# A change to a kernel

A Trainium2 kernel in Tile. Each change is traced through the code before it is run; then its result is given, and at the end why.

## The inputs

From the reference program:

~~~python
D_MODEL = 1024
BATCH = 1
SEQ = 256
DEPTH = 1
PLE_DIM = 256
D_POOL = 512
POOL_WINDOWS = (2, 4, 8, 16)
N_POOL_GROUPS = len(POOL_WINDOWS)
POOL_GROUP = D_POOL // N_POOL_GROUPS
D_ATTN = D_MODEL - D_POOL
N_HEADS = 8
HEAD_DIM = D_ATTN // N_HEADS
MOBA_BLOCK = 256
MOBA_TOPK = 3
Q_CHUNK = 32
NUM_BUCKETS = 32
MAX_DISTANCE = 128
D_FF = 2816
CONV_WIDTH = 3
EPS = 1e-6
D_IN = D_POOL + 3 * D_ATTN
DEPTH_2 = 2
N_MEM = 256
N_MIXERS = 3
HEAD_DIM_2 = 64
MIX_HEADS = 12
MIX_WIDTH = MIX_HEADS * HEAD_DIM_2
XA_HEADS = 4
XA_WIDTH = XA_HEADS * HEAD_DIM_2
OUT_IN = MIX_WIDTH + XA_WIDTH
ROPE_THETA = 500000.0
ROT_DIM = HEAD_DIM_2 // 4
LN_EPS = 1e-5
RMS_EPS = 1e-6
DEEPNORM_ALPHA = (2.0 * DEPTH_2) ** 0.25
DEEPNORM_BETA = (8.0 * DEPTH_2) ** -0.25
NSA_KV_HEADS = 4
NSA_GROUP = MIX_HEADS // NSA_KV_HEADS
NSA_KV_WIDTH = NSA_KV_HEADS * HEAD_DIM_2
CMP_LEN = 32
CMP_STRIDE = 16
CMP_HIDDEN = 128
SEL_BLOCK = 64
SEL_TOPK = 16
WINDOW = 512
NSA_QBLOCK = 32
MLA_Q_RANK = 256
def setup_inputs(seed=0):
    out = dict(first_inputs(seed))
    for name, value in second_inputs(seed + 1).items():
        if name != "x":
            out[name + "_2"] = value
    return out
def setup_inputs(seed=0):
    import zlib
    import numpy as np
    out = dict(_drawn_inputs(seed))
    spreads = {}
    factors = {'conv_b': 3.584,
     'nsa_cmp_pe_2': 6.227,
     'mla_q_norm_2': 8.0,
     'mla_kv_norm_2': 8.0,
     'moe_b_grp_2': 6.314,
     'moe_b_exp_2': 8.0}
    for name, (base, spread) in spreads.items():
        noise = np.random.default_rng([zlib.crc32(name.encode()), seed]).standard_normal(out[name].shape)
        drawn = base * np.exp(spread * noise) if base else spread * noise
        out[name] = __import__('jax').numpy.asarray(drawn.astype(out[name].dtype))
    for name, factor in factors.items():
        out[name] = (out[name] * factor).astype(out[name].dtype)
    return out
~~~

## The kernel

This version passes the check below. Parts that the changes do not touch are left out, as marked.

~~~python
import math
from contextlib import ExitStack
import numpy as np
import concourse.bass as bass
import concourse.tile as tile
from concourse import mybir
from concourse.bass import ds
F32 = mybir.dt.float32
F32R = mybir.dt.float32r
BF = mybir.dt.bfloat16
I32 = mybir.dt.int32
AF = mybir.ActivationFunctionType
OP = mybir.AluOpType
AX = mybir.AxisListType
S = 256
# ... lines 16 to 20 left out
def _columns(parts):
    at, c = {}, 0
    for name, a in parts:
        at[name] = (c, c + a.shape[1])
        c += a.shape[1]
    return at, np.ascontiguousarray(np.concatenate([a for _, a in parts], 1).astype(np.float32))
# ... lines 27 to 31 left out
def _constants():
    p = np.arange(128)
    causal = np.where(p[None, :] <= p[:, None], 0.0, NEG)
    before = (p[:, None] < p[None, :]).astype(np.float32)
# ... lines 36 to 63 left out
    slots = np.broadcast_to(np.arange(CAP, dtype=np.float32)[None, :], (128, CAP))
    at, blob = _columns([
        ("ident", np.eye(128)), ("causal", causal), ("before", before), ("perm", perm), ("inv_n", inv_n),
        ("sgn_n", sgn_n), ("rot_n", rot_n), ("inv_m", inv_m), ("sgn_m", sgn_m), ("cmp01", cmp01.reshape(128, 32)),
        ("cmpneg", cmpneg.reshape(128, 32)), ("head6", head6), ("tie", tie), ("fix", fix), ("slots", slots)])
    d = 255 - np.arange(384)
    buckets = np.zeros((33, 384), np.float32)
    buckets[_rel_bucket(d), np.arange(384)] = (d >= 0)
    buckets[32] = np.where(d >= 0, 0.0, NEG)
    return at, blob, buckets
# ... lines 74 to 76 left out
def _layout(i):
# ... lines 78 to 80 left out
    for l in range(2):
        rb[:20, l] = np.concatenate([f("moe_b_grp_2")[l], f("moe_b_exp_2")[l]])
        w = np.concatenate([f("moe_w_grp_2")[l], f("moe_w_exp_2")[l]], 1)
        rw.append(w.reshape(8, 128, 20).transpose(1, 0, 2).reshape(128, 160))
    pe = f("nsa_cmp_pe_2")[0].reshape(2, 16, 128).transpose(2, 0, 1).reshape(128, 32)
    at, vecs = _columns([
        ("g_mix_pre", _cols(f("g_mix_pre"), 8)), ("g_ffn_pre", _cols(f("g_ffn_pre"), 8)),
        ("pool_scale", _cols(f("pool_scale"), 4)), ("conv_w", _cols(f("conv_w"), 66)), ("conv_b", _cols(f("conv_b"), 22)),
        ("ln_g", _cols(f("ln_g_2"), 32)), ("ln_b", _cols(f("ln_b_2"), 32)), ("q_norm", _cols(f("mla_q_norm_2"), 2)),
        ("kv_norm", _cols(f("mla_kv_norm_2"), 1)), ("rb", rb), ("pe", pe), ("rw", np.concatenate(rw, 1)),
        ("w2", f("nsa_cmp_w2_2")[0].transpose(1, 0, 2).reshape(128, 128))])
    a = {
        "cblob": CBLOB, "buckets": BUCKETS, "vecs": vecs,
        "x": f("x")[0], "xT": f("x")[0].T, "pT": f("p")[0, 0].T, "memT": f("mem_2")[0].T,
        "positions": f("positions_2").astype(np.int32), "rel_bias": f("rel_bias"),
        "rows": np.concatenate([f("g_mix_post"), f("g_ffn_post"), f("ln_g_2").reshape(4, D), f("ln_b_2").reshape(4, D)], 0),
        "w_in": f("w_in")[0], "w_pool": f("w_pool")[0], "w_out": f("w_out")[0], "w_up": f("w_up")[0],
        "w_down": f("w_down")[0], "w_ple": f("w_ple")[0], "w_ple_gate": f("w_ple_gate")[0],
        "nsa_w_in": f("nsa_w_in_2")[0], "cmp_w1": f("nsa_cmp_w1_2")[0], "mla_w_in": f("mla_w_in_2")[0],
        "mla_w_uq": f("mla_w_uq_2")[0], "mla_w_ukv": f("mla_w_ukv_2")[0], "mem_w_kv": f("mem_w_kv_2"),
        "w_out2": f("w_out_2"), "moe_w_gate": f("moe_w_gate_2"), "moe_w_up": f("moe_w_up_2"),
        "moe_w_down": f("moe_w_down_2"),
    }
    return {k: np.ascontiguousarray(v) for k, v in a.items()}, at
ROW = {"g_mix_post": 0, "g_ffn_post": 1}
class K:
    def __init__(self, es, tc, A, vat, dbg):
# ... lines 108 to 127 stand in the diff
        return t
    def chunk(self, w, r0, nr, c0, ncol):
        return self.load(w[r0:r0 + nr, c0:c0 + ncol].rearrange("(k p) f -> p k f", p=128), [128, nr // 128, ncol])
    def c(self, name):
        a, b = CAT[name]
        return self.cst[:, a:b]
    def v(self, name, i=None, n=1):
        a, b = self.vat[name]
        return self.vecs[:, a:b] if i is None else self.vecs[:, a + i:a + i + n]
    def split(self, src, view=None, n=1024):
        nc = self.nc
        hi = self.ws.tile([128, n], F32R, name="whi", tag="whi")
        lo = self.ws.tile([128, n], F32R, name="wlo", tag="wlo")
        h, l = (hi, lo) if view is None else (view(hi), view(lo))
        nc.scalar.copy(h, src)
        nc.vector.tensor_sub(l, src, h)
        return h, l
    def mm3(self, out, lhs, rhs, start, stop):
        mm = self.nc.tensor.matmul
        mm(out, lhs[0], rhs[0], start=start, stop=False)
        mm(out, lhs[0], rhs[1], start=False, stop=False)
        mm(out, lhs[1], rhs[0], start=False, stop=stop)
    def rsqrt(self, v, n):
        nc = self.nc
        i = self.small.tile([128, n], I32, name="rs_i")
        t = self.small.tile([128, n], F32, name="rs_t")
        r = self.small.tile([128, n], F32, name="rs_r")
# ... lines 155 to 157 left out
        for _ in range(3):
# ... lines 159 to 167 left out
    def rms_r(self, ss, n, dim, eps):
        m = self.small.tile([128, n], F32, name="ms")
# ... lines 170 to 181 left out
    def row_bcast(self, pool, row, name):
        t = pool.tile([128, D], F32, name=name)
        r = self.A["rows"][row:row + 1, :]
        self.nc.gpsimd.dma_start(t, bass.AP(tensor=r.tensor, offset=r.offset, ap=[[0, 128], [1, D]]))
        return t
    def setup(self):
        nc, A, keep = self.nc, self.A, self.keep
        self.cst = keep.tile([128, CBLOB.shape[1]], F32, name="cst")
        self.vecs = keep.tile([128, A["vecs"].shape[1]], F32, name="vecs")
        nc.gpsimd.dma_start(self.vecs, A["vecs"])
        nc.gpsimd.dma_start(self.cst, A["cblob"])
        self.ident = self.c("ident")
        self.ones = keep.tile([128, 128], F32, name="ones")
        nc.vector.memset(self.ones, 1.0)
        self.identb = keep.tile([128, 128], BF, name="identb")
        nc.vector.tensor_copy(self.identb, self.ident)
        self.causalb = keep.tile([128, 128], BF, name="causalb")
        nc.vector.tensor_copy(self.causalb, self.c("causal"))
        self.act = self.es.enter_context(self.tc.tile_pool(name="act", bufs=1))
        self.xres = self.es.enter_context(self.tc.tile_pool(name="xres", bufs=1))
    def act_tile(self):
        t = self.act.tile([128, 2, 8, S], F32R, name="actT", tag="actT")
# ... lines 204 to 210 stand in the diff
            nc.vector.scalar_tensor_tensor(P[:, :, :nk], sc, scale, bias, op0=OP.mult, op1=OP.add)
            nc.vector.tensor_reduce(nm, P[:, :, :nk], axis=AX.X, op=OP.max, negate=True)
            src, s = P[:, :, :nk], 1.0
        else:
            nc.vector.tensor_reduce(nm, sc, axis=AX.X, op=OP.max, negate=True)
            nc.vector.tensor_scalar(nm, nm, scale, None, op0=OP.mult)
            src, s = sc, scale
        for i in range(2):
            nc.scalar.activation(P[:, i, :nk], src[:, i], AF.Exp, bias=nm[:, i:i + 1], scale=s,
                                 accum_out=sm[:, i:i + 1])
        nc.vector.reciprocal(sm, sm)
        if coef is not None:
            nc.vector.tensor_mul(sm, sm, coef)
        for i in range(2):
            nc.vector.tensor_scalar(P[:, i, :nk], P[:, i, :nk], sm[:, i:i + 1], None, op0=OP.mult)
        return P
    def prob_t(self, P, nkt, PT, slot):
        nc = self.nc
        p = self.ps()
        for i in range(2):
            for kt in range(nkt):
                c = (i * nkt + kt) * 128
                nc.tensor.transpose(p[:, c:c + 128], P[:, i, kt * 128:(kt + 1) * 128], self.ident)
# ... lines 234 to 237 left out
            nc.scalar.copy(PT[:, :, slot(0):slot(0) + 2], pv)
        else:
            nc.scalar.copy(PT[:, :, slot(0)], pv[:, :, 0])
            nc.vector.tensor_copy(PT[:, :, slot(1)], pv[:, :, 1])
    def mixT_out(self, p, j, dst):
        self.nc.scalar.copy(dst[0][:, j], p[:, :S])
        self.nc.vector.tensor_sub(dst[1][:, j], p[:, :S], dst[0][:, j])
    def block1(self):
        nc, A, tc = self.nc, self.A, self.tc
        es = ExitStack()
        self.ws = es.enter_context(tc.tile_pool(name="ws", bufs=2))
        x = self.xres.tile([128, 2, D], F32, name="x", tag="x")
        mx = ExitStack()
        pm = mx.enter_context(tc.tile_pool(name="mixer", bufs=1))
        pt = mx.enter_context(tc.tile_pool(name="mixtmp", bufs=2))
        self.aw = pt
# ... lines 254 to 266 stand in the diff
        nc.vector.tensor_scalar(R, pr[:, :S], 1.0 / D, 1e-6, op0=OP.mult, op1=OP.add)
        nc.scalar.activation(R, R, AF.Sqrt)
        nc.vector.reciprocal(R, R)
        pr2 = self.ps()
        for t in range(2):
            nc.tensor.transpose(pr2[:, t * 128:(t + 1) * 128], R[:, t * 128:(t + 1) * 128], self.ident)
            nc.vector.tensor_copy(r_tok[:, t:t + 1], pr2[:, t * 128:t * 128 + 1])
        def proj(c0, evac):
            for c in range(2):
                w = self.chunk(A["w_in"], 0, D, c0 + 256 * c, 256)
                for j in range(2):
                    wv = self.split(w[:, :, j * 128:(j + 1) * 128], lambda a: a.rearrange("p (k f) -> p k f", k=8))
                    p = self.ps()
                    for k in range(8):
# ... lines 281 to 290 stand in the diff
                r = slice(64 * s, 64 * s + 64)
                nc.vector.tensor_mul(kz[r, 2 * j + s], p[r], R[r])
        proj(1024, k_evac)
        pv = [self.ps() for _ in range(2)]
        for c in range(2):
            w = self.chunk(A["w_in"], 512 * c, 512, 1536, 512)
            for kk in range(2):
                wv = self.split(w[:, 2 * kk:2 * kk + 2], lambda a: a.rearrange("p (k f) -> p k f", k=2))
                for j in range(2):
                    k = 4 * c + 2 * kk + j
                    for t in range(2):
                        ts_ = slice(t * 128, t * 128 + 128)
# ... lines 303 to 326 stand in the diff
                nk = 128 * (qt + 1)
                s = self.ps()
                sv = s.rearrange("p (i k) -> p i k", i=2)[:, :, :nk]
                nc.tensor.matmul(sv, q[:, j, qt * 128:qt * 128 + 128], kz[:, 2 * j:2 * j + 2, :nk], start=True, stop=True)
                P = self.softmax_pair(sv, nk, bias=bias[:, 2 * j:2 * j + 2, (128 - 128 * qt):], scale=0.125)
# ... lines 332 to 338 stand in the diff
            w_ = 2 << g
            cur, width = u[:, g], 1
            while width < w_:
                nxt = pt.tile([128, S], F32, name="win", tag="win")
                nc.vector.tensor_copy(nxt[:, :width], cur[:, :width])
                nc.vector.tensor_add(nxt[:, width:], cur[:, width:], cur[:, :S - width])
                cur, width = nxt, 2 * width
            f = CAT["fix"][0] + 15 * g
            nc.vector.tensor_mul(cur[:, :w_ - 1], cur[:, :w_ - 1], self.cst[:, f:f + w_ - 1])
            pl = pt.tile([128, S], F32, name="pl", tag="pl")
            nc.vector.scalar_tensor_tensor(pl, cur, 1.0 / w_, u[:, g], op0=OP.mult, op1=OP.subtract)
            pp = self.ps()
            nc.tensor.matmul(pp[:, :S], wp[:, g], pl, start=True, stop=True)
            sc = self.v("pool_scale", g)
            nc.scalar.activation(mixT[0][:, g], pp[:, :S], AF.Copy, scale=sc)
            nc.vector.scalar_tensor_tensor(mixT[1][:, g], pp[:, :S], sc, mixT[0][:, g], op0=OP.mult, op1=OP.subtract)
        self.show("mixT", mixT[0].bitcast(F32))
        nc.gpsimd.dma_start(x, A["x"].rearrange("(t p) d -> p t d", p=128))
        gpost = self.row_bcast(pm, 0, "gpost")
        Y = self.out_proj(A["w_out"], mixT)
        self.rms_residual(pt, x, Y, gpost)
        self.show("x1", x)
        mx.close()
        fx = ExitStack()
        pf = fx.enter_context(tc.tile_pool(name="ffn", bufs=1))
        pg = fx.enter_context(tc.tile_pool(name="ffntmp", bufs=2))
        xn = pf.tile([128, 2, D], F32, name="xn")
        for t in range(2):
            ss = self.small.tile([128, 1], F32, name="ss")
            nc.scalar.activation(xn[:, t], x[:, t], AF.Square, accum_out=ss)
            r = self.rms_r(ss, 1, D, 1e-6)
            nc.vector.tensor_scalar(xn[:, t], x[:, t], r, None, op0=OP.mult)
        h = self.act_tile()
        def evac(k, p):
            g = self.v("g_ffn_pre", k)
            nc.scalar.activation(h[0][:, k], p, AF.Copy, scale=g)
# ... lines 375 to 382 stand in the diff
            ah = pg.tile([128, 2, S], F32R, name="ah")
            al = pg.tile([128, 2, S], F32R, name="al")
            for j in range(2):
                ft = 2 * c + j
                pgv = []
                for w in (wg, wu):
                    wv = self.split(w[:, :, j * 128:(j + 1) * 128], lambda a: a.rearrange("p (k f) -> p k f", k=8))
                    p = self.ps()
                    for k in range(8):
                        self.mm3(p[:, :S], (wv[0][:, k], wv[1][:, k]), (h[0][:, k], h[1][:, k]), k == 0, k == 7)
                    pgv.append(p)
                pgt, pvl = pgv
                cv = pg.tile([128, S], F32, name="cv")
                nc.scalar.activation(cv, pgt[:, :S], AF.Identity, scale=self.v("conv_w", 44 + ft), bias=self.v("conv_b", ft))
                nc.vector.scalar_tensor_tensor(cv[:, 1:], pgt[:, :S - 1], self.v("conv_w", 22 + ft), cv[:, 1:], op0=OP.mult, op1=OP.add)
                nc.vector.scalar_tensor_tensor(cv[:, 2:], pgt[:, :S - 2], self.v("conv_w", ft), cv[:, 2:], op0=OP.mult, op1=OP.add)
                ge = pg.tile([128, S], F32, name="ge")
                nc.scalar.activation(ge, cv, AF.Gelu_apprx_tanh)
                nc.vector.tensor_mul(ge, ge, pvl[:, :S])
                nc.scalar.copy(ah[:, j], ge)
                nc.vector.tensor_sub(al[:, j], ge, ah[:, j])
            wd = self.chunk(A["w_down"], 256 * c, 256, 0, D)
            for j in range(2):
                wv = self.split(wd[:, j])
                for t in range(2):
                    ts_ = slice(t * 128, t * 128 + 128)
                    for n in range(2):
# ... lines 410 to 419 stand in the diff
        nc.gpsimd.dma_start(pTr, A["pT"].rearrange("(k p) t -> p k t", p=128))
        ph = pe.tile([128, 2, S], F32R, name="ph")
        pl = pe.tile([128, 2, S], F32R, name="pl")
        nc.scalar.copy(ph, pTr)
        nc.vector.tensor_sub(pl, pTr, ph)
        pw = pe.tile([128, 2, D], F32, name="pw")
        wple = self.chunk(A["w_ple"], 0, 256, 0, D)
        PW = [[self.ps() for _ in range(2)] for _ in range(2)]
        for k in range(2):
            wv = self.split(wple[:, k])
            for t in range(2):
                ts_ = slice(t * 128, t * 128 + 128)
                for n in range(2):
                    ns = slice(n * 512, n * 512 + 512)
                    self.mm3(PW[t][n], (ph[:, k, ts_], pl[:, k, ts_]), (wv[0][:, ns], wv[1][:, ns]), k == 0, k == 1)
# ... lines 435 to 437 left out
        h = self.act_tile()
# ... lines 439 to 443 left out
        for t in range(2):
            for n in range(2):
                ns = slice(n * 512, n * 512 + 512)
                sg = pe.tile([128, 512], F32, name="sg", bufs=2)
                nc.scalar.activation(sg, Z[t][n], AF.Sigmoid)
                nc.vector.tensor_mul(sg, sg, pw[:, t, ns])
                nc.vector.tensor_add(x[:, t, ns], x[:, t, ns], sg)
        self.show("x3", x)
        ex.close()
        es.close()
        return x
    def pv(self, o, PT, vs):
        mm = self.nc.tensor.matmul
        for s in range(2):
            mm(o[64 * s:64 * s + 64, :S], vs[s][:, 0], PT[:, s, 0:2], start=True, stop=False)
# ... lines 459 to 465 stand in the diff
                for kk in range(2):
                    wv = self.split(wc[:, 2 * kk:2 * kk + 2], lambda a: a.rearrange("p (k f) -> p k f", k=2))
                    for j in range(2):
                        k = 4 * c + 2 * kk + j
                        for t in range(2):
                            ts_ = slice(t * 128, t * 128 + 128)
                            self.mm3(Y[t][n], (hT[0][:, k, ts_], hT[1][:, k, ts_]), (wv[0][:, j], wv[1][:, j]), k == 0, k == 7)
        return Y
    def rms_residual(self, pool, x, Y, g):
        nc = self.nc
        for t in range(2):
            sq = pool.tile([128, 512], F32, name="rr_sq", tag="rr")
            ss = self.small.tile([128, 2], F32, name="ss2")
            for n in range(2):
                nc.scalar.activation(sq, Y[t][n], AF.Square, accum_out=ss[:, n:n + 1])
            s1 = self.small.tile([128, 1], F32, name="ss1")
            nc.vector.tensor_add(s1, ss[:, 0:1], ss[:, 1:2])
            r = self.rms_r(s1, 1, D, 1e-6)
            for n in range(2):
                ns = slice(n * 512, n * 512 + 512)
                tmp = pool.tile([128, 512], F32, name="rr_t", tag="rr")
                nc.vector.scalar_tensor_tensor(tmp, Y[t][n], r, g[:, ns], op0=OP.mult, op1=OP.mult)
                nc.vector.tensor_add(x[:, t, ns], x[:, t, ns], tmp)
    def rope_tables(self):
        nc, A, keep = self.nc, self.A, self.keep
# ... lines 491 to 494 left out
        with self.tc.tile_pool(name="rope", bufs=1) as pr:
            pi = pr.tile([128, S], I32, name="pi")
            p = A["positions"]
            nc.gpsimd.dma_start(pi, bass.AP(tensor=p.tensor, offset=p.offset, ap=[[0, 128], [1, S]]))
# ... lines 499 to 502 left out
            def sincos(inv):
# ... lines 504 to 524 left out
                nc.scalar.activation(cs, b, AF.Sin, scale=-1.0, bias=half_pi)
# ... lines 526 to 547 left out
    def tproj256(self, w, c0, h, dst):
        nc = self.nc
        wc = self.chunk(w, 0, D, c0, 256)
        ps = [self.ps() for _ in range(2)]
# ... lines 552 to 560 left out
    def mem_kv(self, l, pool):
        nc, A = self.nc, self.A
# ... lines 563 to 565 left out
        with self.tc.tile_pool(name=f"mem{l}", bufs=1) as pm:
            mh = pm.tile([128, 8, S], F32R, name="mh")
            ml = pm.tile([128, 8, S], F32R, name="ml")
# ... lines 569 to 579 left out
    def cross(self, xq, mixT):
        nc = self.nc
        mkz, mv = self.mem
        for j in range(2):
            PT = self.aw.tile([128, 2, 2, S], F32, name="PTx", tag="PT", bufs=self.ptb)
            for qt in range(2):
# ... lines 586 to 588 left out
                P = self.softmax_pair(sv, 256, scale=0.125)
                p = self.ps()
                for i in range(2):
                    for kt in range(2):
                        cc = (i * 2 + kt) * 128
                        nc.tensor.transpose(p[:, cc:cc + 128], P[:, i, kt * 128:(kt + 1) * 128], self.ident)
# ... lines 595 to 602 left out
            self.mixT_out(o, 6 + j, mixT)
    def nsa(self, x):
        nc, A, tc = self.nc, self.A, self.tc
        es = ExitStack()
        self.ws = es.enter_context(tc.tile_pool(name="ws_n", bufs=2))
        self.mem_kv(0, es.enter_context(tc.tile_pool(name="mkv_n", bufs=1)))
        pn = es.enter_context(tc.tile_pool(name="nsa", bufs=1))
        pt = es.enter_context(tc.tile_pool(name="nsat", bufs=2))
        self.aw = pt
        h = self.act_tile()
# ... lines 613 to 617 left out
        def rope(p, outs, C, Sg, n):
# ... lines 619 to 625 left out
            for dst, r in outs:
# ... lines 627 to 665 left out
        for i, c0 in ((0, 768), (1, 1024)):
            kc = pn.tile([128, 2, S], F32, name="kc", tag="kc", bufs=2)
            self.fproj(W, c0, 256, h, lambda j, p, kc=kc: nc.scalar.copy(kc[:, j], p))
            kp = pn.tile([128, 4, 128], F32, name="kp", tag="kp", bufs=2)
# ... lines 670 to 673 left out
            bt = pn.tile([128, 16, 64], F32, name="blk", tag="blk", bufs=2)
# ... lines 675 to 679 left out
            blk.append(bt)
# ... lines 681 to 708 left out
        for c in range(2):
            hv = pn.tile([128, 6, 16], F32, name="hv", tag="hv", bufs=2)
# ... lines 711 to 721 left out
        for qt in range(2):
# ... lines 723 to 730 left out
            mx = self.small.tile([128, 12], F32, name="cmx")
            sm = self.small.tile([128, 12], F32, name="csm")
            nc.vector.tensor_add(sc, p[:, :192].rearrange("p (h n) -> p h n", h=12), neg)
            nc.vector.tensor_reduce(mx, sc, axis=AX.X, op=OP.max)
            nc.vector.tensor_sub(sc, sc, mx.unsqueeze(2).to_broadcast([128, 12, 16]))
            nc.scalar.activation(sc, sc, AF.Exp, scale=0.125)
            nc.vector.tensor_mul(sc, sc, m01)
            nc.vector.tensor_reduce(sm, sc, axis=AX.X, op=OP.add)
            nc.vector.tensor_scalar(sm, sm, 1e-30, None, op0=OP.max)
            nc.vector.reciprocal(sm, sm)
            nc.vector.tensor_mul(sm, sm, gates[:, qt, :, 0])
            nc.vector.tensor_mul(sc, sc, sm.unsqueeze(2).to_broadcast([128, 12, 16]))
            p = self.ps()
            scf = sc.rearrange("p h n -> p (h n)")
            for c in range(2):
                nc.tensor.transpose(p[:96, c * 128:(c + 1) * 128], scf[:, c * 96:(c + 1) * 96], self.ident)
# ... lines 747 to 753 stand in the diff
                c, r = divmod(hd, 6)
                kv = hd // 3
                qi = q[:, 3 * c + r % 3]
                PT = pt.tile([128, 2, 3, 128], F32, name="PT", tag="PT", bufs=self.ptb)
# ... lines 758 to 764 stand in the diff
                        nc.tensor.matmul(sv[:, i, nk - 128:], self.identb, self.causalb, start=False, stop=(i == 1))
                    P = self.softmax_pair(sv, nk, coef=gates[:, qt, hd, 1:3], scale=0.125)
                    self.prob_t(P, qt + 1, PT, (lambda kt: 0) if qt == 0 else (lambda kt: 1 + kt))
            mm = nc.tensor.matmul
            for s in range(2):
                hd = 2 * j + s
                c, r = divmod(hd, 6)
                mm(o[64 * s:64 * s + 64, :S], vb[:96, c, r], PcT[:, c], start=True, stop=False)
            for i in range(2):
                for s in range(2):
                    kv = (2 * j + s) // 3
                    mm(o[64 * s:64 * s + 64, :S], vs[:, i, 0, kv * 64:kv * 64 + 64], PTs[s][:, i, 0:2], start=False, stop=False)
                for s in range(2):
                    kv = (2 * j + s) // 3
                    mm(o[64 * s:64 * s + 64, 128:S], vs[:, i, 1, kv * 64:kv * 64 + 64], PTs[s][:, i, 2], start=False, stop=(i == 1))
            self.mixT_out(o, j, mixT)
        self.cross(xq, mixT)
        self.show("mix0", mixT[0].bitcast(F32))
        self.residual_ln(pt, x, self.out_proj(A["w_out2"][0], mixT))
        es.close()
    def mla(self, x):
        nc, A, tc = self.nc, self.A, self.tc
        es = ExitStack()
        self.ws = es.enter_context(tc.tile_pool(name="ws_m", bufs=2))
        self.mem_kv(1, es.enter_context(tc.tile_pool(name="mkv_m", bufs=1)))
        pn = es.enter_context(tc.tile_pool(name="mla", bufs=1))
        pt = es.enter_context(tc.tile_pool(name="mlat", bufs=2))
        self.aw = pt
        h = self.act_tile()
# ... lines 794 to 808 left out
        sq = pn.tile([128, 3, S], F32, name="sqm")
        def lat(i, p, gain):
            nc.scalar.activation(sq[:, i], p, AF.Square)
# ... lines 812 to 844 left out
        R = []
        for tiles, dim in (((0, 1), 256), ((2,), 128)):
            p = self.ps()
            for i in tiles:
                nc.tensor.matmul(p[:, :S], self.ones, sq[:, i], start=(i == tiles[0]), stop=(i == tiles[-1]))
# ... lines 850 to 853 left out
            R.append(r)
        r_kv = pn.tile([128, 2], F32, name="r_kv")
        p = self.ps()
        for t in range(2):
            nc.tensor.transpose(p[:, t * 128:(t + 1) * 128], R[1][:, t * 128:(t + 1) * 128], self.ident)
            nc.vector.tensor_copy(r_kv[:, t:t + 1], p[:, t * 128:t * 128 + 1])
        TR = pn.tile([128, S], F32, name="TR")
        nc.vector.tensor_mul(TR, self.Tq, R[0])
        wu = self.load(A["mla_w_ukv"], [128, 1536]).rearrange("p (h a f) -> p a h f", h=12, a=2)
        v = pn.tile([128, 2, 12, 64], F32, name="v")
        for a in range(2):
            for hb in range(2):
                wv = self.split(wu[:, a, 6 * hb:6 * hb + 6], lambda z: z.rearrange("p (h f) -> p h f", h=6), n=384)
                if a == 0:
                    for i in range(3):
# ... lines 869 to 873 left out
                        nc.vector.tensor_mul(kall[:64, hd:hd + 2], p[:64].rearrange("p (s q) -> p s q", s=2),
                                             R[1][:64].unsqueeze(1).to_broadcast([64, 2, S]))
# ... lines 876 to 897 left out
        mixT = self.act_tile()
        scale = 1.0 / math.sqrt(96.0)
        for j in range(6):
            PT = pt.tile([128, 2, 3, 128], F32, name="PT", tag="PT", bufs=self.ptb)
            for qt in range(2):
                nk = 128 * (qt + 1)
                sp = self.ps()
                sv = sp.rearrange("p (i k) -> p i k", i=2)[:, :, :nk]
# ... lines 906 to 908 left out
                P = self.softmax_pair(sv, nk, scale=scale)
                self.prob_t(P, qt + 1, PT, (lambda kt: 0) if qt == 0 else (lambda kt: 1 + kt))
            o = self.ps()
            self.pv(o, PT, [v[:, :, 2 * j + s] for s in range(2)])
            self.mixT_out(o, j, mixT)
        self.cross(xq, mixT)
        self.show("mix1", mixT[0].bitcast(F32))
        self.residual_ln(pt, x, self.out_proj(A["w_out2"][1], mixT))
        es.close()
    def residual_ln(self, pool, x, Y):
        nc = self.nc
        for t in range(2):
            st = self.small.tile([128, 2, 6], F32, name="ln_st")
            mv = self.small.tile([128, 2], F32, name="ln_mv")
            for n in range(2):
                ns = slice(n * 512, n * 512 + 512)
                nc.vector.scalar_tensor_tensor(x[:, t, ns], x[:, t, ns], ALPHA, Y[t][n], op0=OP.mult, op1=OP.add)
                nc.vector.bn_stats(st[:, n], x[:, t, ns])
            nc.vector.bn_aggr(mv, st)
            ve = self.small.tile([128, 1], F32, name="ln_ve")
# ... lines 929 to 931 left out
    def moe(self, l, x):
        nc, A, tc = self.nc, self.A, self.tc
        es = ExitStack()
        pn = es.enter_context(tc.tile_pool(name=f"moe{l}", bufs=1))
        pt = es.enter_context(tc.tile_pool(name=f"moet{l}", bufs=2))
# ... lines 937 to 939 left out
        xT = pn.tile([128, 8, S], F32, name="xT")
        self.transposed(x, lambda k, p: nc.scalar.activation(xT[:, k], p, AF.Identity, scale=lng(k), bias=lnb(k)))
        rw = self.v("rw")[:, 160 * l:160 * l + 160].rearrange("p (k n) -> p k n", k=8)
        p = self.ps()
        for k in range(8):
            nc.tensor.matmul(p[:20, :S], rw[:, k], xT[:, k], start=(k == 0), stop=(k == 7))
        lT = pn.tile([20, S], F32, name="lT")
        nc.scalar.activation(lT, p[:20, :S], AF.Identity, bias=self.v("rb")[:20, l:l + 1], scale=1.0)
# ... lines 948 to 992 left out
        nc.gpsimd.tensor_copy(befb, self.c("before"))
# ... lines 994 to 1008 left out
        nc.vector.tensor_mul(w, ex[:, 2:10].rearrange("p (t g) e -> p t (g e)", t=2), self_)
        s2 = pn.tile([128, 2, 2], F32, name="s2")
        nc.vector.tensor_reduce(s2[:, 0], w, axis=AX.X, op=OP.add)
        nc.vector.tensor_reduce(s2[:, 1], ex[:, 0:2], axis=AX.X, op=OP.add)
        nc.vector.tensor_mul(s2[:, 0], s2[:, 0], s2[:, 1])
        nc.vector.reciprocal(s2[:, 0], s2[:, 0])
        gate = pn.tile([128, 2, 16], F32, name="gate")
        nc.vector.tensor_mul(gate, w, s2[:, 0].unsqueeze(2).to_broadcast([128, 2, 16]))
        ghl = pn.tile([128, 2, 16, 2], F32R, name="ghl")
        nc.scalar.copy(ghl[:, :, :, 0], gate)
        nc.vector.tensor_sub(ghl[:, :, :, 1], gate, ghl[:, :, :, 0])
        self.show(f"gate{l}", gate)
        slots = self.c("slots").unsqueeze(1).to_broadcast([128, 2, CAP])
        def places(pr):
            Sp = pt.tile([128, 2, 128], F32R, name="Sp", bufs=3)
            for t in range(2):
# ... lines 1025 to 1032 stand in the diff
            for d4 in range(2):
                p = self.ps()
                for dd in range(4):
                    dsl = slice((4 * d4 + dd) * 128, (4 * d4 + dd) * 128 + 128)
                    o = p[:, dd * 128:dd * 128 + 128]
                    for t in range(2):
                        nc.tensor.matmul(o, xh[:, t, dsl], Sp[:, t], start=(t == 0), stop=False)
                        nc.tensor.matmul(o, xl[:, t, dsl], Sp[:, t], start=False, stop=(t == 1))
                for dd in range(4):
                    k = 4 * d4 + dd
                    nc.scalar.activation(xg[:, k], p[:, dd * 128:dd * 128 + 128], AF.Identity, scale=lng(k), bias=lnb(k))
            p = self.ps()
            for t in range(2):
                nc.tensor.matmul(p[:, 256:260], Sp[:, t], ghl[:, t, 2 * pr:2 * pr + 2].rearrange("p e h -> p (e h)"),
                                 start=(t == 0), stop=(t == 1))
            for t in range(2):
# ... lines 1049 to 1051 left out
            gw = self.small.tile([128, 1], F32, name="gw")
# ... lines 1053 to 1056 left out
            for w_ in ("moe_w_gate", "moe_w_up"):
# ... lines 1058 to 1066 left out
                gu.append(p)
# ... lines 1068 to 1079 left out
            yp = [self.ps() for _ in range(2)]
# ... lines 1081 to 1083 left out
                        nc.tensor.matmul(yp[n][64 * e:64 * e + 64], hT[:, k, 64 * e:64 * e + 64],
                                         wd[k // 2, e][:, k % 2, n * 512:n * 512 + 512], start=(k == 0), stop=(k == 3))
            yh = pt.tile([128, 2, 512], F32R, name="yh", bufs=1)
            yl = pt.tile([128, 2, 512], F32R, name="yl", bufs=1)
            for n in range(2):
                nc.scalar.copy(yh[:, n], yp[n])
                nc.vector.tensor_sub(yl[:, n], yp[n], yh[:, n])
            for t in range(2):
                for n in range(2):
                    st = ST[:, t * 128:t * 128 + 128]
                    nc.tensor.matmul(F[t][n], st, yh[:, n], start=(pr == 0), stop=False)
                    nc.tensor.matmul(F[t][n], st, yl[:, n], start=False, stop=(pr == 7))
            if pr == 0:
                g, b = self.row_bcast(pn, 2 + 2 * l, "lg"), self.row_bcast(pn, 6 + 2 * l, "lb")
                for t in range(2):
                    nc.gpsimd.tensor_mul(x[:, t], x[:, t], g)
# ... lines 1100 to 1106 stand in the diff
        nc, A, tc = self.nc, self.A, self.tc
        og = pn.tile([128, 16, 2], F32, name="og")
        nc.vector.scalar_tensor_tensor(og.rearrange("p e t -> p t e"), pos, CAP - 0.5, gate, op0=OP.is_gt, op1=OP.mult)
        rv = nc.values_load(over[0:1, 0:1], min_val=0, max_val=1)
        with tc.If(rv > 0):
            with tc.For_i(0, 16) as e:
                oge = pn.tile([128, 2], F32, name="oge")
                nc.vector.tensor_copy(oge, og[:, ds(e, 1)].rearrange("p e t -> p (e t)"))
                hd = pt.tile([128, 8, 128], F32, name="xg")
                hdv = hd.rearrange("p k c -> p (k c)").rearrange("p (t f) -> p t f", t=2)
# ... lines 1117 to 1123 stand in the diff
                        nc.sync.dma_start(wt, A[w][l].rearrange("e d f -> (e d) f")[ds(e * D + k * 128, 128), :])
                        for t in range(2):
                            nc.tensor.matmul(ps[w, t], xT[:, k, t * 128:t * 128 + 128], wt, start=(k == 0), stop=(k == 7))
                for t in range(2):
                    nc.scalar.activation(hdv[:, t], ps["moe_w_gate", t], AF.Silu)
# ... lines 1129 to 1139 stand in the diff
                        nc.sync.dma_start(wt, A["moe_w_down"][l].rearrange("e f d -> (e f) d")[ds(e * 512 + k * 128, 128), n * 512:n * 512 + 512])
                        for t in range(2):
                            nc.tensor.matmul(ps[t][n], hT[:, 4 * t + k], wt, start=(k == 0), stop=(k == 3))
                for t in range(2):
                    for n in range(2):
                        ns = slice(n * 512, n * 512 + 512)
                        nc.vector.scalar_tensor_tensor(x[:, t, ns], ps[t][n], 1.0 / ALPHA, x[:, t, ns], op0=OP.mult, op1=OP.add)
    def finish(self, x, out):
        nc = self.nc
        with self.tc.tile_pool(name="fin", bufs=1) as pn:
            g, b = self.row_bcast(pn, 2 + 3, "lg"), self.row_bcast(pn, 6 + 3, "lb")
            for t in range(2):
                nc.vector.tensor_mul(x[:, t], x[:, t], g)
                nc.vector.tensor_add(x[:, t], x[:, t], b)
                nc.sync.dma_start(out[t * 128:t * 128 + 128], x[:, t])
def body(tc, A, out, vat, dbg=None, stage=9):
    def stop(x):
        tc.nc.sync.dma_start(out.rearrange("(t p) d -> p t d", p=128), x)
# ... lines 1158 to 1164 stand in the diff
        k.nsa(x)
        if stage == 2:
            return stop(x)
        k.moe(0, x)
        if stage == 3:
            return stop(x)
        k.mla(x)
        if stage == 4:
            return stop(x)
        k.moe(1, x)
        k.finish(x, out)
def kernel(**inputs):
    import concourse.bacc as _bacc
    from concourse.bass_utils import run_bass_kernel_spmd as _run
    nc = _bacc.Bacc("TRN2", target_bir_lowering=False, num_devices=1)
    lay, vat = _layout(inputs)
    arrays = {f"in_{k}_dram": v for k, v in lay.items()}
    A = {k: nc.dram_tensor(f"in_{k}_dram", v.shape, mybir.dt.from_np(v.dtype), kind="ExternalInput").ap()
# ... lines 1183 to 1188 left out
~~~

## The check

Each version is built for the chip and then run in the instruction-level simulator with its race detector on. The run must end, and the outputs must be finite and agree with the reference within bounds. A version can fail by a data race, a semaphore race, a deadlock, NaN or inf, wrong values, a read of memory that it has not written, or a refusal by the build. The simulator fills memory that was never written with NaN and refuses most reads of bytes that still belong to an earlier tile. Tile gives a tile its slot at its first write; tiles of one tag take their slots in the order in which the code first writes them, while other ready work may be reordered; a deadlock over slots is found when the kernel is built.

## Change 1, to the kernel above

~~~diff
--- before.py
+++ after.py
@@ -108,20 +108,15 @@
         self.es, self.tc, self.nc, self.A, self.vat, self.dbg = es, tc, tc.nc, A, vat, dbg
         self.ring = es.enter_context(tc.tile_pool(name="ring", bufs=RING))
         self.keep = es.enter_context(tc.tile_pool(name="keep", bufs=1))
-        self.PS = es.enter_context(tc.tile_pool(name="ps", bufs=4, space=bass.MemoryType.PSUM))
+        self.PS = es.enter_context(tc.tile_pool(name="ps", bufs=8, space=bass.MemoryType.PSUM))
         self.dram = es.enter_context(tc.tile_pool(name="dram", bufs=1, space=bass.MemoryType.DRAM))
-        self.small = es.enter_context(tc.tile_pool(name="small", bufs=3))
-        self.nps = 0
+        self.small = es.enter_context(tc.tile_pool(name="small", bufs=8))
         self.ptb = 2
-        self.both = True
     def show(self, name, ap):
         if name in self.dbg:
             self.nc.sync.dma_start(self.dbg[name], ap)
-    def ps(self, tag=None):
-        if tag is None:
-            self.nps += 1
-            tag = "acc" if self.both and self.nps % 2 else "mm"
-        return self.PS.tile([128, 512], F32, name="ps_" + tag, tag=tag)
+    def ps(self):
+        return self.PS.tile([128, 512], F32, name="ps", tag="ps")
     def load(self, src, shape):
         t = self.ring.tile(shape, F32, name="ring", tag="ring")
         self.nc.sync.dma_start(t, src)
@@ -204,7 +199,7 @@
         return t[:, 0], t[:, 1]
     def softmax_pair(self, sc, nk, coef=None, bias=None, scale=1.0):
         nc = self.nc
-        P = self.aw.tile([128, 2, 256], F32, name="prob", tag="prob")
+        P = self.aw.tile([128, 2, 256], F32, name="prob", tag="prob", bufs=4)
         nm = self.small.tile([128, 2], F32, name="nm")
         sm = self.small.tile([128, 2], F32, name="sm")
         if bias is not None:
@@ -254,13 +249,28 @@
         xT = pm.tile([128, 8, S], F32, name="xT", tag="xT")
         nc.sync.dma_start(xT, A["xT"].rearrange("(k p) t -> p k t", p=128))
         h = self.act_tile()
-        sq = pm.tile([128, 8, S], F32, name="sq", tag="bias")
+        relb = pm.tile([33, 8], F32, name="relb")
+        nc.vector.memset(relb, 1.0)
+        nc.gpsimd.dma_start(relb[:32], A["rel_bias"])
+        bk = pm.tile([33, 384], F32, name="bk")
+        nc.gpsimd.dma_start(bk, A["buckets"])
+        pb = self.ps()
+        nc.tensor.matmul(pb[:8, :384], relb, bk, start=True, stop=True)
+        tab = pm.tile([8, 384], F32, name="tab")
+        nc.vector.tensor_copy(tab, pb[:8, :384])
+        scr = self.dram.tile([8, 384], F32, name="scr")
+        nc.gpsimd.dma_start(scr, tab)
+        skew = self.dram.tile([128, 8, 384], F32, name="skew")
+        nc.gpsimd.dma_start(skew, bass.AP(tensor=scr.tensor, offset=scr.offset, ap=[[0, 128], [384, 8], [1, 384]]))
+        bias = pm.tile([128, 8, S], F32, name="bias")
+        nc.gpsimd.dma_start(bias, bass.AP(tensor=skew.tensor, offset=skew.offset + 127, ap=[[8 * 384 - 1, 128], [384, 8], [1, S]]))
+        sq = pm.tile([128, 8, S], F32, name="sq", tag="kz")
         pr = self.ps()
         for k in range(8):
             g = self.v("g_mix_pre", k)
             nc.scalar.activation(h[0][:, k], xT[:, k], AF.Copy, scale=g)
             nc.vector.scalar_tensor_tensor(h[1][:, k], xT[:, k], g, h[0][:, k], op0=OP.mult, op1=OP.subtract)
-            nc.gpsimd.tensor_mul(sq[:, k], xT[:, k], xT[:, k])
+            nc.vector.tensor_mul(sq[:, k], xT[:, k], xT[:, k])
             nc.tensor.matmul(pr[:, :S], self.ones, sq[:, k], start=(k == 0), stop=(k == 7))
         R = pm.tile([128, S], F32, name="R")
         r_tok = pm.tile([128, 2], F32, name="r_tok")
@@ -281,10 +291,9 @@
                         self.mm3(p[:, :S], (wv[0][:, k], wv[1][:, k]), (h[0][:, k], h[1][:, k]), k == 0, k == 7)
                     evac(2 * c + j, p[:, :S])
         q = pm.tile([128, 4, S], F32, name="q")
-        kz = pm.tile([128, 8, S], F32, name="kz")
+        kz = pm.tile([128, 8, S], F32, name="kz", tag="kz")
         nc.gpsimd.memset(kz, 0.0)
         v = pm.tile([128, 2, 512], F32, name="v")
-        u = pm.tile([128, 4, S], F32, name="u")
         proj(512, lambda j, p: nc.vector.tensor_mul(q[:, j], p, R))
         def k_evac(j, p):
             for s in range(2):
@@ -303,24 +312,7 @@
                         self.mm3(pv[t], (h[0][:, k, ts_], h[1][:, k, ts_]), (wv[0][:, j], wv[1][:, j]), k == 0, k == 7)
         for t in range(2):
             nc.scalar.activation(v[:, t], pv[t], AF.Copy, scale=r_tok[:, t:t + 1])
-        proj(0, lambda j, p: nc.vector.tensor_mul(u[:, j], p, R))
-        self.show("u", u)
-        relb = pm.tile([33, 8], F32, name="relb")
-        nc.vector.memset(relb, 1.0)
-        nc.gpsimd.dma_start(relb[:32], A["rel_bias"])
-        bk = pm.tile([33, 384], F32, name="bk")
-        nc.gpsimd.dma_start(bk, A["buckets"])
-        pb = self.ps()
-        nc.tensor.matmul(pb[:8, :384], relb, bk, start=True, stop=True)
-        tab = pm.tile([8, 384], F32, name="tab")
-        nc.vector.tensor_copy(tab, pb[:8, :384])
-        scr = self.dram.tile([8, 384], F32, name="scr")
-        nc.sync.dma_start(scr, tab)
-        skew = self.dram.tile([128, 8, 384], F32, name="skew")
-        nc.sync.dma_start(skew, bass.AP(tensor=scr.tensor, offset=scr.offset, ap=[[0, 128], [384, 8], [1, 384]]))
-        bias = pm.tile([128, 8, S], F32, name="bias", tag="bias")
-        nc.sync.dma_start(bias, bass.AP(tensor=skew.tensor, offset=skew.offset + 127, ap=[[8 * 384 - 1, 128], [384, 8], [1, S]]))
-        mixT = self.act_tile()
+        outs = []
         for j in range(4):
             PT = pt.tile([128, 2, 3, 128], F32, name="PT", tag="PT", bufs=self.ptb)
             for qt in range(2):
@@ -332,7 +324,13 @@
                 self.prob_t(P, qt + 1, PT, (lambda kt: 0) if qt == 0 else (lambda kt: 1 + kt))
             o = self.ps()
             self.pv(o, PT, [v[:, :, (2 * j + s) * 64:(2 * j + s) * 64 + 64] for s in range(2)])
-            self.mixT_out(o, 4 + j, mixT)
+            outs.append(o)
+        u = pm.tile([128, 4, S], F32, name="u")
+        proj(0, lambda j, p: nc.vector.tensor_mul(u[:, j], p, R))
+        self.show("u", u)
+        mixT = self.act_tile()
+        for j in range(4):
+            self.mixT_out(outs[j], 4 + j, mixT)
         wp = pm.tile([128, 4, 128], F32, name="wp")
         nc.gpsimd.dma_start(wp, A["w_pool"].rearrange("g c d -> c g d"))
         for g in range(4):
@@ -375,8 +373,7 @@
             nc.vector.scalar_tensor_tensor(h[1][:, k], p, g, h[0][:, k], op0=OP.mult, op1=OP.subtract)
         self.transposed(xn, evac)
         gpost = self.row_bcast(pf, 1, "gpost")
-        self.both = False
-        Y = [[self.ps("acc") for _ in range(2)] for _ in range(2)]
+        Y = [[self.ps() for _ in range(2)] for _ in range(2)]
         for c in range(11):
             wg = self.chunk(A["w_up"], 0, D, 256 * c, 256)
             wu = self.chunk(A["w_up"], 0, D, 2816 + 256 * c, 256)
@@ -410,10 +407,10 @@
                         ns = slice(n * 512, n * 512 + 512)
                         self.mm3(Y[t][n], (ah[:, j, ts_], al[:, j, ts_]), (wv[0][:, ns], wv[1][:, ns]),
                                  c + j == 0, c == 10 and j == 1)
-        self.both = True
         self.rms_residual(pg, x, Y, gpost)
         self.show("x2", x)
         fx.close()
+        self.rope_tables()
         ex = ExitStack()
         pe = ex.enter_context(tc.tile_pool(name="ple", bufs=1))
         pTr = pe.tile([128, 2, S], F32, name="pTr")
@@ -459,7 +456,7 @@
         for s in range(2):
             mm(o[64 * s:64 * s + 64, 128:S], vs[s][:, 1], PT[:, s, 2], start=False, stop=True)
     def out_proj(self, w, hT):
-        Y = [[self.ps("acc") for _ in range(2)] for _ in range(2)]
+        Y = [[self.ps() for _ in range(2)] for _ in range(2)]
         for n in range(2):
             for c in range(2):
                 wc = self.chunk(w, 512 * c, 512, 512 * n, 512)
@@ -747,7 +744,7 @@
             nc.scalar.copy(PcT[:, :, qt * 128:(qt + 1) * 128], p[:96, :256].rearrange("p (c q) -> p c q", c=2))
         mixT = self.act_tile()
         for j in range(6):
-            o = self.ps("acc")
+            o = self.ps()
             PTs = []
             for s in range(2):
                 hd = 2 * j + s
@@ -758,7 +755,7 @@
                 PTs.append(PT)
                 for qt in range(2):
                     nk = 128 * (qt + 1)
-                    sp = self.ps("mm")
+                    sp = self.ps()
                     sv = sp.rearrange("p (i k) -> p i k", i=2)[:, :, :nk]
                     nc.tensor.matmul(sv, qi[:, qt * 128:qt * 128 + 128], kall[:, kv, :, :nk], start=True, stop=False)
                     for i in range(2):
@@ -1025,8 +1022,7 @@
                 nc.vector.tensor_tensor(Sp[:, t].rearrange("p (e c) -> p e c", e=2), slots,
                                         pos[:, t, 2 * pr:2 * pr + 2].unsqueeze(2).to_broadcast([128, 2, CAP]), op=OP.is_equal)
             return Sp
-        self.both = False
-        F = [[self.ps("acc") for _ in range(2)] for _ in range(2)]
+        F = [[self.ps() for _ in range(2)] for _ in range(2)]
         for pr in range(8):
             Sp = places(pr)
             xg = pt.tile([128, 8, 128], F32, name="xg")
@@ -1100,7 +1096,6 @@
                     nc.gpsimd.tensor_add(x[:, t], x[:, t], b)
             if pr == 1:
                 self.overflow(l, pn, pt, x, xT, gate, pos, over)
-        self.both = True
         self.residual_ln(pt, x, F)
         es.close()
     def overflow(self, l, pn, pt, x, xT, gate, pos, over):
@@ -1117,7 +1112,7 @@
                 ps = {}
                 for w in ("moe_w_gate", "moe_w_up"):
                     for t in range(2):
-                        ps[w, t] = self.ps("mm")
+                        ps[w, t] = self.ps()
                 for w in ("moe_w_gate", "moe_w_up"):
                     for k in range(8):
                         wt = pt.tile([128, 512], F32, name="hd")
@@ -1129,11 +1124,11 @@
                     nc.vector.scalar_tensor_tensor(hdv[:, t], hdv[:, t], oge[:, t:t + 1], ps["moe_w_up", t], op0=OP.mult, op1=OP.mult)
                 hT = pt.tile([128, 8, 128], F32, name="xg")
                 for t in range(2):
-                    p = self.ps("mm")
+                    p = self.ps()
                     for k in range(4):
                         nc.tensor.transpose(p[:, k * 128:k * 128 + 128], hdv[:, t, k * 128:k * 128 + 128], self.ident)
                     nc.vector.tensor_copy(hT[:, 4 * t:4 * t + 4], p.rearrange("p (k c) -> p k c", k=4))
-                ps = [[self.ps("mm") for _ in range(2)] for _ in range(2)]
+                ps = [[self.ps() for _ in range(2)] for _ in range(2)]
                 for k in range(4):
                     for n in range(2):
                         wt = pt.tile([128, 512], F32, name="hd")
@@ -1158,7 +1153,6 @@
     with ExitStack() as es:
         k = K(es, tc, A, vat, dbg or {})
         k.setup()
-        k.rope_tables()
         x = k.block1()
         if stage == 1:
             return stop(x)
~~~

### Trace

1. The diff, in order:
 - Pools: PSUM `ps` goes from `bufs=4` under tags `mm` and `acc` to `bufs=8` under one tag `ps`; `small` goes from 3 to 8 buffers; `nps` and `both` go.
 - `softmax_pair`: tag `prob` gets `bufs=4`.
 - `block1` start: the relative-bias chain (`relb`, `bk`, `pb`, `tab`, `scr`, `skew`, `bias`) moves up with its DMAs on gpsimd; `sq` moves from tag `bias` to tag `kz`; its multiply goes from gpsimd to vector.
 - `kz` shares tag `kz`; `u` and `proj(0, ...)` move behind attention; four `o` tiles wait in `outs`; `mixT` is created later.
 - FFN, `out_proj`, `nsa`, `moe`, `overflow`: tag arguments go.
 - `rope_tables` moves from `body` to after `fx.close()`.

2. PSUM total. A `[128, 512]` F32 tile is 2048 bytes per partition, one bank. Before, 2 tags × 4 = 8 banks; after, 1 × 8 = 8 banks. The Trainium skill's PSUM page gives 8 banks per partition, so the pool fits exactly.

3. Can the FFN accumulators starve the temporaries? First writes at c=0 run: gate j=0, up j=0, gate j=1, up j=1, then `Y[0][0]`, `Y[0][1]`, `Y[1][0]`, `Y[1][1]`. That is eight slots at most. At c=1 the four Y tiles stay live, and the next gate and up need slots released by c=0's `cv` and `tensor_mul(ge, ge, pvl...)`. Those readers depend on no later PSUM tile. At c=5 there are again 4 held and 4 turning over; at c=10 the last `mm3` stops and `rms_residual` frees Y. Tile takes a slot from a free pool rather than by a fixed position, so the held four do not block a rotation. The four spare banks equal the old `mm` count.

4. Attention with `outs`. In j=0 the live tiles are `s`, `prob_t`'s `p`, then `o`. By j=3 three `o` tiles are held and five slots serve `s`, `p` and the fourth `o`. After the loop four are held; `proj(0)` writes four `p` tiles in turn, each freed by `tensor_mul(u[:, j], p, R)`, which needs only `R` and `u`. Four free slots cover that.

5. Is there a cycle between `outs` and the activation slot? `act` has `bufs=1`, so `mixT` must wait until `h` is released. The last reader of `h` is now `proj(0)`, and `mixT_out` reads `outs` afterwards. `proj(0)` waits for neither `mixT` nor the release of `outs`. The chain is attention, `proj(0)`, release of `h`, `mixT_out`, release of `outs`, with no edge backward. The pool branch then writes `mixT[0][:, g]` for g 0..3, while `mixT_out` wrote 4..7, so all eight columns are written before `out_proj`.

6. `sq` on tag `kz`. Both are `[128, 8, S]` F32, 8192 bytes. All eight `sq[:, k]` are written by vector and read by the eight `pr` matmuls. `nc.gpsimd.memset(kz, 0.0)` is first write of the next holder and waits for those matmuls. The matmuls need `ones`, `xT` and vector work, none behind the memset. The memset covers the whole tile before `k_evac` fills its 64-partition halves, so the other halves are zero. Nothing reads `sq` after `pr`.

7. The moved bias chain. `memset(relb, 1.0)` writes 33 rows, then the DMA replaces 0..31, leaving row 32 at one; the overlap orders them. `pb[:8, :384]` is written by one matmul and copied to `tab`. `skew` and `bias` each read what the prior DMA wrote. The skill's DMA page warns that two DMAs on one queue are not ordered by the queue, so the semaphore is needed; `scr` and `skew` are pool tiles, and the APs are built on `scr.tensor` and `skew.tensor`, which Tile tracks. Bounds: the largest index is 127 + 127·3071 + 7·384 + 255 = 393087, below 128·3072 = 393216. F32 to F32 needs no cast.

8. Gpsimd queue order. In order stand `vecs`, `cst`, `relb`, `bk`, `scr`, `skew`, `bias`, then the `kz` memset. `scr` waits for `tab`, which waits for `relb` and `bk`, both earlier. No waited-for item stands behind its waiter. `bias` is a separate 8192-byte tile now, while `sq` shares tag `kz`: the mixer total keeps the same pair of 8 KiB slots.

9. Vector replaces gpsimd for the square: `tensor_mul(sq[:, k], xT[:, k], xT[:, k])` has both SBUF inputs starting at partition 0, so the cross-quadrant hazard of the skill's VectorE page does not arise.

10. `rope_tables` moved. Its `keep` tiles serve `nsa` and `mla`, called after `block1`. No printed line of `block1` reads `Tq` or a rope table before the new call. `ws` is still open there while the mixer and FFN pools are closed, so the `rope` pool meets less occupancy than the mixer did. The body of `rope_tables` is partly left out.

11. `nsa`: `o` is first written after both heads' `sp` and `prob_t` tiles, so it takes its slot last and holds one of eight. Its four-quadrant accumulation is unchanged. `out_proj` opens four Y tiles and no others.

12. `moe`: the four `F` tiles first write at pr=0 after `yp`; at pr=1 the temporaries have four slots, as `mm` did. `overflow` takes four gate and up tiles: 4 + 4 = 8. The transposes' `p` comes after `Silu` and the product free the four, and the final four `ps` come after the copies to `hT`. `yp` is freed by `yh` and `yl` before. At pr=7 `F` stops, and `residual_ln` reads it.

13. SBUF growth. `prob` gains 2 × 2048 = 4096 bytes per attention phase. `small` gains five copies of tiles of a few to 48 data bytes each. The totals depend on `RING` and left-out tiles, so no sum can be formed; printed phases show no sign of a nearly full partition. Remaining doubt sits here and in left-out `ps` calls.

14. Weighing. No certain fault was found. The riskiest new access is `mixT_out` reading `outs` across `proj(0)`; it closes because the held four leave four banks and `mixT` waits only on `h`. A slot deadlock or a space refusal is the residual risk. The forecast is that the version passes.

Verdict before the run: it passes the check (chance of passing: 77 in 100).

### Result

The version deadlocked.

~~~text
DeadlockException: Deadlock detected!
Tile Sp_6476 (needed by I-6477, InstTensorTensor from kernel.py::1022) is waiting for a slot of tag 'Sp' (without tag= or offset=, a tile's tag is its name) of pool 'moet0' (bufs=3); all of that tag's slots are held by Sp_6008, Sp_6164, Sp_6320.
Tile ps_5883 (needed by I-5867, BassTileConditionalBlock from kernel.py::1106) is waiting for a slot of tag 'ps' (without tag= or offset=, a tile's tag is its name) of pool 'ps' (bufs=8); only 4 of that tag's slots are held (by ps_5527, ps_5528, ps_5529, ps_5530), but this control-flow block can't start until as many are free as its body uses.
Tile ring_6126 (needed by I-6127, InstDMACopy from kernel.py::122) is waiting for a slot of tag 'ring' (without tag= or offset=, a tile's tag is its name) of pool 'ring' (bufs=9); all of that tag's slots are held by ring_6064, ring_6066, ring_6068, ring_6070, ring_6089, ring_6091, ring_6093, ring_6095, ring_6124.
If the tiles on a line above must be live at the same time, raise bufs= for their tag or give some of them another tag.
  line 1179, in kernel: with tile.TileContext(nc) as tc:
~~~

## Trying a fix

The message says the conditional block of line 1106, `with tc.If(rv > 0):`, needs a slot for ps_5883 in `ps` (bufs=8). Four slots are held, by ps_5527 to ps_5530, the tiles of `F`, first written at pr=0 and read only by `residual_ln`. Four are free, yet the block starts only with as many as its body uses. `overflow` creates 4 gate and up tiles, 2 transposes and 4 outputs: 10 tiles, never more than four needed at once. Merging `mm` and `acc` lets that body claim more than four. `F` cannot end before the block, since pr=2 to 7 follow; `Sp` and `ring` back up behind it. A repair must bring the body to four slots. Reusing its first four tiles does this and keeps the single tag; no other conditional block is printed.

~~~diff
--- before.py
+++ after.py
@@ -1125,9 +1125,9 @@
                 hT = pt.tile([128, 8, 128], F32, name="xg")
                 for t in range(2):
-                    p = self.ps()
+                    p = ps["moe_w_gate", t]
                     for k in range(4):
                         nc.tensor.transpose(p[:, k * 128:k * 128 + 128], hdv[:, t, k * 128:k * 128 + 128], self.ident)
                     nc.vector.tensor_copy(hT[:, 4 * t:4 * t + 4], p.rearrange("p (k c) -> p k c", k=4))
-                ps = [[self.ps() for _ in range(2)] for _ in range(2)]
+                ps = [[ps[w, t] for w in ("moe_w_gate", "moe_w_up")] for t in range(2)]
                 for k in range(4):
                     for n in range(2):
~~~

The body now creates four PSUM tiles, and 8 - 4 = 4 slots are free beside `F`. Each reuse is a whole bank: the transposes overwrite gate tiles after `Silu` has read them, and the outputs start with start=True after the product and the copies to `hT`. Tile orders these reuses. The exact fit leaves no spare, and a later phase may still hide a space refusal or a deadlock. Passing is the likelier outcome. Chance of passing: 82 in 100.

The patched version passed the check.

The pass confirms that four tiles in the body let it start beside `F`. The patch cures the fault and keeps the single tag; inside `overflow`, later writes to a bank wait for its earlier readers. Whether the run took the branch is not shown, and the patched version was not run on a chip. "A repair must bring the body to four slots" is too strict: running the block, with the updates of `x` that it builds on, before the first write of `F` would leave all eight slots free for it. That `F` holds the four slots is likely, as the message gives only tile numbers.

## Why change 1 failed

This control-flow block starts only when as many slots of tag `ps` are free as its body uses; this rule comes from the message. The exact reserve of the failing body is not printed. Ten requests alone do not decide it, since the same ten fitted the four slots of `mm` before; under one tag of eight slots the body could use more than four, and only four were free. Before the change, `F` asked for `self.ps("acc")` and the body for `self.ps("mm")`, so none of `F`'s slots counted against the block.

On a chip. The build stops while the instructions are being ordered, so no program exists and nothing reaches a chip.

The trace in hindsight. Step 12 went wrong: "`overflow` takes four gate and up tiles: 4 + 4 = 8. The transposes' `p` comes after `Silu` and the product free the four". It reached the right place and counted the four held `F` banks, but it treated the block like straight-line code and missed that it can't start until as many slots are free as its body uses. Printed code pointed there: `with tc.If(rv > 0)` runs at `pr == 1`, between `start=(pr == 0)` and `stop=(pr == 7)` on `F`. The removed `self.ps("mm")` calls in that body were the sign that the separation mattered.

Step 3's argument, that four held and four turning over is enough, fits the FFN loop, and the message names no tile there; it does not carry over to a control-flow block. Step 14 ranked `outs` as riskiest. The message does not name it, and the patched version passes with `outs` unchanged.

To carry over. When tags of a pool, in PSUM or SBUF, are merged or given another `bufs=`, check every `tc.If` or `tc.For_i` body: the slots of a tag that it uses for tiles first written in it must be free before the block starts, so subtract tiles of that tag that are live across the block.
